# Two-layer hybrid decoder with windowed attention, spatial gating and convolutional FFN

A Trainium2 kernel in Tile, and a series of changes to it. Each change is traced through the code, then its result is given.

The kernel runs two decoder layers over 1,088 token columns (1,024 prompt and 64 sample tokens), kept feature-major in `xs` and processed in the three column ranges of `THIRDS`. `nc.sync` loads each weight unit, ScalarE and VectorE split it into float32r high and low parts, and TensorE forms each projection with these units from three products accumulated in PSUM. Nine token blocks go through the gating branch and through attention, where prompt blocks hold their scores in `comb`, use a sink in the softmax denominator and combine the current and previous block's values, while block 8 attends to the caches. PSUM is eight banks, four under tag `mm` and four under tag `at`, and the SBUF tiles taken with `big` rotate through 18 slots of tag `b`. Tile generates the semaphores from tile accesses, and `after` adds issue-order edges that keep some loads behind the attention work.

## The inputs

The reference program's inputs, by name, type and shape:

~~~text
x_prompt: float32 [1, 1024, 1024]
x_sample: float32 [8, 8, 1024]
cache_k: float32 [2, 8, 128, 2, 64]
cache_v: float32 [2, 8, 128, 2, 64]
cache_conv: float32 [2, 8, 2, 5632]
c_prompt: float32 [1, 1024]
c_sample: float32 [8, 1024]
w_ada: float32 [2, 1024, 6144]
b_ada: float32 [2, 6144]
g_attn: float32 [2, 1024]
w_in: float32 [2, 1024, 1792]
g_q: float32 [2, 64]
g_k: float32 [2, 64]
sinks: float32 [2, 8]
ln_g: float32 [2, 4, 128]
ln_b: float32 [2, 4, 128]
w_s: float32 [2, 4, 128, 128]
b_s: float32 [2, 4, 128]
w_out: float32 [2, 1024, 1024]
g_ffn: float32 [2, 1024]
w_ffn_in: float32 [2, 1024, 5632]
conv_w: float32 [2, 3, 5632]
conv_b: float32 [2, 5632]
w_ffn_out: float32 [2, 2816, 1024]
~~~

## The kernel

This version passes the check below.

~~~python
from contextlib import ExitStack
import concourse.bass as bass
import concourse.tile as tile
from concourse import mybir
from concourse._compat import with_exitstack
F32 = mybir.dt.float32
F32R = mybir.dt.float32r
I32 = mybir.dt.int32
AF = mybir.ActivationFunctionType
ALU = mybir.AluOpType
AX = mybir.AxisListType
PSUM = bass.MemoryType.PSUM
DRAM = bass.MemoryType.DRAM
P = 128
D = 1024
KD = D // P
NP = 1024
NSEQ = 8
DT = 8
NS = NSEQ * DT
T = NP + NS
DEPTH = 2
HD = 64
DFF = 2816
NF = DFF // P
NCH = 2 * NF
EPS = 1e-6
NEG = -1e30
MAGIC = float(0x5F3759DF)
THIRDS = ((0, 384), (384, 384), (768, 320))
NT = 9
U_ZV, U_ZU, U_QKV, U_O, U_FI, U_FO = 0, 4, 8, 14, 22, 66
NUNIT = 88
C_ID, C_ONE, C_CUR, C_MCUR, C_MPRV, C_BLK, C_COS, C_SIN = 0, 128, 256, 384, 512, 640, 704, 848
NCST = 992
L_BADA, L_GA, L_GF, L_CW, L_CB, L_GQ, L_GK, L_SINK, L_SINKS = 0, 48, 56, 64, 196, 240, 304, 368, 376
NLC = 380
@with_exitstack
def hybrid_decoder_kernel(
    ctx: ExitStack,
    tc: tile.TileContext,
    x_t, w, w_ada, c_t, cst, lc, ws, ln, bs, cache_k, cache_v, smask, halo,
    y, o_kp, o_vp, o_cp, o_ks, o_vs, o_g, o_cs,
):
    nc = tc.nc
    cp = ctx.enter_context(tc.tile_pool(name="cp", bufs=1))
    wp = ctx.enter_context(tc.tile_pool(name="wp", bufs=1))
    hp = ctx.enter_context(tc.tile_pool(name="hp", bufs=1))
    bp = ctx.enter_context(tc.tile_pool(name="bp", bufs=1))
    sp = ctx.enter_context(tc.tile_pool(name="sp", bufs=2))
    ps = ctx.enter_context(tc.tile_pool(name="ps", bufs=4, space=PSUM))
    dp = ctx.enter_context(tc.tile_pool(name="dp", bufs=1, space=DRAM))
    NB = 18
    def big(shape, dt, nm):
        return bp.tile(shape, dt, tag="b", name=nm, bufs=NB)
    def bank(tag, nm):
        return ps.tile([P, 512], F32, tag=tag, name=nm, bufs=4)
    def after(inst, prev):
        tc.add_manual_dep(
            inst.ins, prev.ins.name,
            mybir.DependencyInfo(mybir.DependencyClass.NoSync, mybir.DependencyReason.DATA),
            reason="issue order")
    cs = cp.tile([P, NCST], F32, name="cs")
    ident = cs[:, C_ID:C_ID + P]
    ones = cs[:, C_ONE:C_ONE + P]
    mcur = cs[:, C_MCUR:C_MCUR + P]
    mprv = cs[:, C_MPRV:C_MPRV + P]
    cos_t = cs[:, C_COS:C_COS + 144].rearrange("p (j d) -> p j d", d=16)
    sin_t = cs[:, C_SIN:C_SIN + 144].rearrange("p (j d) -> p j d", d=16)
    cact = cp.tile([P, KD, 32], F32, name="cact")
    nc.sync.dma_start(out=cact, in_=c_t)
    nc.scalar.activation(out=cact, in_=cact, func=AF.Silu)
    nc.sync.dma_start(out=cs, in_=cst)
    lcs = {}
    mods = {}
    def load_lc(l):
        lcs[l] = cp.tile([P, NLC], F32, tag="lc", name=f"lc{l}", bufs=2)
        nc.sync.dma_start(out=lcs[l], in_=lc[l])
        mods[l] = cp.tile([P, 48, 9], F32, tag="mod", name=f"mod{l}", bufs=2)
    def ada(l, q, use_big=False):
        pm = bank("at", f"ada{l}{q}")
        for k in range(KD):
            if use_big:
                raw = big([P, 1024], F32, f"rb{l}{q}{k}")
            else:
                raw = wp.tile([P, 1024], F32, tag="raw", name=f"ra{l}{q}{k}", bufs=2)
            nc.sync.dma_start(out=raw, in_=w_ada[l, q, k])
            for j in range(4):
                nc.tensor.matmul(pm[32 * j:32 * j + 32, :256], lhsT=cact[:, k, :],
                                 rhs=raw[:, 256 * j:256 * j + 256],
                                 start=(k == 0), stop=(k == KD - 1))
        sb = sp.tile([P, 256], F32, tag="adasb", name=f"adasb{l}{q}", bufs=1)
        nc.vector.tensor_copy(sb, pm[:, :256])
        pt = bank("at", f"adat{l}{q}")
        for i in range(2):
            nc.tensor.transpose(pt[:, i * P:(i + 1) * P], sb[:, i * P:(i + 1) * P], ident)
        out = mods[l][:, 8 * q:8 * q + 8, :].rearrange("p (j i) t -> p i j t", i=2)
        src = pt[:, :256].rearrange("p (i j t) -> p i j t", i=2, j=4)[:, :, :, :9]
        b = lcs[l][:, L_BADA + 8 * q:L_BADA + 8 * q + 8].rearrange("p (j i) -> p i j", i=2)
        for i in range(2):
            nc.vector.tensor_tensor(out=out[:, i], in0=src[:, i],
                                    in1=b[:, i].unsqueeze(2).to_broadcast([P, 4, 9]), op=ALU.add)
    def unit(l, u):
        raw = wp.tile([P, 1024], F32, tag="raw", name=f"r{l}_{u}", bufs=2)
        nc.sync.dma_start(out=raw, in_=w[l, u])
        wh = wp.tile([P, 1024], F32R, tag="wh", name=f"wh{l}_{u}", bufs=6)
        wl = wp.tile([P, 1024], F32R, tag="wl", name=f"wl{l}_{u}", bufs=6)
        nc.scalar.activation(out=wh, in_=raw, func=AF.Copy)
        nc.vector.tensor_tensor(out=wl, in0=raw, in1=wh.bitcast(F32), op=ALU.subtract)
        return wh, wl
    def rsq(out, x, n, nm):
        y0 = sp.tile([P, n], F32, tag=f"ry{n}", name=f"ry{nm}", bufs=1)
        t0 = sp.tile([P, n], F32, tag=f"rt{n}", name=f"rt{nm}", bufs=1)
        nc.vector.tensor_scalar(out=y0.bitcast(I32), in0=x.bitcast(I32), scalar1=1, scalar2=None,
                                op0=ALU.logical_shift_right)
        nc.vector.tensor_scalar(out=y0.bitcast(I32), in0=y0.bitcast(I32), scalar1=-1.0, scalar2=MAGIC,
                                op0=ALU.mult, op1=ALU.add)
        for i in range(3):
            nc.vector.tensor_tensor(out=t0, in0=y0, in1=y0, op=ALU.mult)
            nc.vector.scalar_tensor_tensor(out=t0, in0=t0, scalar=-0.5, in1=x, op0=ALU.mult, op1=ALU.mult)
            nc.vector.scalar_tensor_tensor(out=out if i == 2 else y0, in0=t0, scalar=1.5, in1=y0,
                                           op0=ALU.add, op1=ALU.mult)
    def split(h, lo, x):
        nc.scalar.activation(out=h, in_=x, func=AF.Copy)
        nc.vector.tensor_tensor(out=lo, in0=x, in1=h.bitcast(F32), op=ALU.subtract)
    def h_tiles(t, nm):
        n = THIRDS[t][1]
        tag = "2" if t == 2 else ""
        bufs = 1 if t == 2 else 2
        hh = hp.tile([P, KD, n], F32R, tag="hh" + tag, name=f"hh{nm}{t}", bufs=bufs)
        hl = hp.tile([P, KD, n], F32R, tag="hl" + tag, name=f"hl{nm}{t}", bufs=bufs)
        return hh, hl
    def square_add(acc, xm, t, m, nm):
        o, n = THIRDS[t]
        if m == 0:
            nc.scalar.activation(out=acc[:, o:o + n], in_=xm[:, o:o + n], func=AF.Square)
        else:
            sq = sp.tile([P, 384], F32, tag="nsq", name=f"nsq{nm}{t}{m}", bufs=2)
            nc.scalar.activation(out=sq[:, :n], in_=xm[:, o:o + n], func=AF.Square)
            nc.vector.tensor_tensor(out=acc[:, o:o + n], in0=acc[:, o:o + n], in1=sq[:, :n], op=ALU.add)
    def norm(l, t, xs, acc, goff, qsh, qsc, nm):
        o, n = THIRDS[t]
        A = norm_scale(l, goff, qsc, nm) if t == 0 else norm_a[0]
        norm_a[0] = A
        sh = mods[l][:, 8 * qsh:8 * qsh + 8, :]
        pt = bank("at", f"nrm{nm}{t}")
        nj = (n + P - 1) // P
        ms = sp.tile([P, 3], F32, tag="ms", name=f"ms{nm}{t}")
        rr = sp.tile([P, 3], F32, tag="rr", name=f"rr{nm}{t}")
        for j in range(nj):
            m = min(P, n - j * P)
            nc.tensor.matmul(pt[:m, j:j + 1], lhsT=acc[:, o + j * P:o + j * P + m], rhs=ones[:, :1],
                             start=True, stop=True)
        if n < nj * P:
            nc.vector.memset(ms, 1.0)
            nc.vector.tensor_scalar(out=ms[:, :nj - 1], in0=pt[:, :nj - 1], scalar1=1.0 / D, scalar2=EPS,
                                    op0=ALU.mult, op1=ALU.add)
            m = n - (nj - 1) * P
            nc.vector.tensor_scalar(out=ms[:m, nj - 1:nj], in0=pt[:m, nj - 1:nj], scalar1=1.0 / D,
                                    scalar2=EPS, op0=ALU.mult, op1=ALU.add)
        else:
            nc.vector.tensor_scalar(out=ms, in0=pt[:, :nj], scalar1=1.0 / D, scalar2=EPS,
                                    op0=ALU.mult, op1=ALU.add)
        rsq(rr, ms, 3, f"n{nm}{t}")
        rb = bank("at", f"nrb{nm}{t}")
        for j in range(nj):
            m = min(P, n - j * P)
            dg = sp.tile([P, P], F32, tag="dg", name=f"dg{nm}{t}{j}", bufs=2)
            nc.vector.tensor_scalar(out=dg, in0=ident, scalar1=rr[:, j:j + 1], scalar2=None, op0=ALU.mult)
            nc.tensor.matmul(rb[:, j * P:j * P + m], lhsT=ones, rhs=dg[:, :m], start=True, stop=True)
        hh, hl = h_tiles(t, nm)
        np_ = min(n, NP - o)
        for k in range(KD):
            hf = big([P, 384], F32, f"hf{nm}{t}{k}")
            nc.vector.tensor_tensor(out=hf[:, :n], in0=xs[k][:, o:o + n], in1=rb[:, :n], op=ALU.mult)
            nc.vector.tensor_scalar(out=hf[:, :np_], in0=hf[:, :np_], scalar1=A[:, k, :1],
                                    scalar2=sh[:, k, :1], op0=ALU.mult, op1=ALU.add)
            if np_ < n:
                v = hf[:, np_:n].rearrange("p (s i) -> p s i", i=DT)
                nc.vector.tensor_tensor(out=v, in0=v, in1=A[:, k, 1:].unsqueeze(2).to_broadcast([P, NSEQ, DT]),
                                        op=ALU.mult)
                nc.vector.tensor_tensor(out=v, in0=v, in1=sh[:, k, 1:].unsqueeze(2).to_broadcast([P, NSEQ, DT]),
                                        op=ALU.add)
            split(hh[:, k, :], hl[:, k, :], hf[:, :n])
        return hh, hl
    norm_a = [None]
    def norm_scale(l, goff, qsc, nm):
        A = sp.tile([P, KD, 9], F32, tag="A", name=f"A{nm}", bufs=2)
        nc.vector.scalar_tensor_tensor(
            out=A, in0=mods[l][:, 8 * qsc:8 * qsc + 8, :], scalar=1.0,
            in1=lcs[l][:, goff:goff + 8].unsqueeze(2).to_broadcast([P, KD, 9]), op0=ALU.add, op1=ALU.mult)
        return A
    def residual(l, t, xm, pt, q, m, nm):
        o, n = THIRDS[t]
        g = mods[l][:, 8 * q + m, :]
        np_ = min(n, NP - o)
        nc.vector.scalar_tensor_tensor(out=xm[:, o:o + np_], in0=pt[:, :np_], scalar=g[:, :1],
                                       in1=xm[:, o:o + np_], op0=ALU.mult, op1=ALU.add)
        if np_ < n:
            tmp = sp.tile([P, NSEQ, DT], F32, tag="res", name=f"res{nm}{m}")
            nc.vector.tensor_tensor(out=tmp, in0=pt[:, np_:n].rearrange("p (s i) -> p s i", i=DT),
                                    in1=g[:, 1:].unsqueeze(2).to_broadcast([P, NSEQ, DT]), op=ALU.mult)
            xv = xm[:, NP:].rearrange("p (s i) -> p s i", i=DT)
            nc.vector.tensor_tensor(out=xv, in0=xv, in1=tmp, op=ALU.add)
    def mm3(pt, lh, ll, rh, rl, first, last):
        nc.tensor.matmul(pt, lhsT=lh, rhs=rh, start=first, stop=False)
        nc.tensor.matmul(pt, lhsT=lh, rhs=rl, start=False, stop=False)
        nc.tensor.matmul(pt, lhsT=ll, rhs=rh, start=False, stop=last)
    def chunk3(pts, wh, wl, k, rh, rl, first, last, thirds=(0, 1, 2)):
        for lhsT, r, f, e in ((wh, rh, first, False), (wh, rl, False, False), (wl, rh, False, last)):
            for t in thirds:
                n = THIRDS[t][1]
                nc.tensor.matmul(pts[t][:, :n], lhsT=lhsT, rhs=r[t][:, k, :], start=f, stop=e)
    tags = ["mm", "at"]
    load_lc(0)
    xs = []
    for m in range(KD):
        xm = big([P, T], F32, f"x0_{m}")
        nc.sync.dma_start(out=xm, in_=x_t[m])
        xs.append(xm)
    ada(0, 1, True)
    ada(0, 0, True)
    acc = big([P, T], F32, "acc0")
    for t in range(3):
        for m in range(KD):
            square_add(acc, xs[m], t, m, "i")
    for l in range(DEPTH):
        L = lcs[l]
        if l + 1 < DEPTH:
            load_lc(l + 1)
        if l > 0:
            xd = dp.tile([KD, P, T], F32, tag="xd", name=f"xd{l}")
            for m in range(KD):
                nc.sync.dma_start(out=xd[m], in_=xs[m])
            x_src = xd
        else:
            x_src = x_t
        h = [norm(l, t, xs, acc, L_GA, 0, 1, f"a{l}") for t in range(3)]
        HH = [a for a, _ in h]
        HL = [b for _, b in h]
        def htile(j):
            t = min(j // 3, 2)
            o = (960 if j == 8 else j * P) - THIRDS[t][0]
            return t, o
        wst = big([P, 4, P], F32, f"ws{l}")
        nc.sync.dma_start(out=wst, in_=ws[l, :, :, :P])
        wsb = big([P, 4, NS], F32, f"wsb{l}")
        nc.sync.dma_start(out=wsb, in_=ws[l, :, :, P:])
        nc.vector.tensor_tensor(out=wst, in0=wst, in1=mcur.unsqueeze(1).to_broadcast([P, 4, P]), op=ALU.mult)
        nc.vector.tensor_tensor(out=wsb, in0=wsb,
                                in1=cs[:, C_BLK:C_BLK + NS].unsqueeze(1).to_broadcast([P, 4, NS]), op=ALU.mult)
        lnt = big([P, 2, 512], F32, f"ln{l}")
        nc.sync.dma_start(out=lnt, in_=ln[l])
        bst = big([P, 4, P + NS], F32, f"bs{l}")
        nc.sync.dma_start(out=bst, in_=bs[l])
        zb = [big([P, T], F32, f"zb{l}_{g}") for g in range(4)]
        uz = [unit(l, U_ZV + i) for i in range(4)]
        for j in range(NT):
            t, o = htile(j)
            pt = bank("mm", f"zv{l}_{j}")
            for k in range(KD):
                wh = uz[k // 2][0].rearrange("p (k n) -> p k n", k=2)[:, k % 2]
                wl = uz[k // 2][1].rearrange("p (k n) -> p k n", k=2)[:, k % 2]
                mm3(pt, HH[t][:, k, o:o + P], HL[t][:, k, o:o + P], wh, wl, k == 0, k == KD - 1)
            gz = big([P, 4, P], F32, f"gz{l}_{j}")
            nc.scalar.activation(out=gz, in_=pt.rearrange("p (g w) -> p g w", g=4), func=AF.Gelu_apprx_tanh)
            st = sp.tile([P, 4, 6], F32, tag="bst", name=f"bst{l}_{j}")
            mv = sp.tile([P, 4, 2], F32, tag="bmv", name=f"bmv{l}_{j}")
            for g in range(4):
                nc.vector.bn_stats(out=st[:, g], in_=gz[:, g])
                nc.vector.bn_aggr(out=mv[:, g], in_=st[:, g])
            vr = sp.tile([P, 4], F32, tag="vr", name=f"vr{l}_{j}")
            rs = sp.tile([P, 4], F32, tag="rs", name=f"rs{l}_{j}")
            nc.vector.tensor_scalar(out=vr, in0=mv[:, :, 1], scalar1=EPS, scalar2=None, op0=ALU.add)
            rsq(rs, vr, 4, f"z{l}_{j}")
            for g in range(4):
                nc.vector.tensor_scalar(out=gz[:, g], in0=gz[:, g], scalar1=mv[:, g, :1], scalar2=rs[:, g:g + 1],
                                        op0=ALU.subtract, op1=ALU.mult)
            gf = gz.rearrange("p g w -> p (g w)")
            nc.vector.tensor_tensor(out=gf, in0=gf, in1=lnt[:, 0], op=ALU.mult)
            nc.vector.tensor_tensor(out=gf, in0=gf, in1=lnt[:, 1], op=ALU.add)
            pz = bank("at", f"z{l}_{j}")
            n = P if j < 8 else NS
            for g in range(4):
                nc.tensor.matmul(pz[:, g * n:g * n + n], lhsT=gz[:, g],
                                 rhs=wst[:, g] if j < 8 else wsb[:, g], start=True, stop=True)
            for g in range(4):
                nc.vector.tensor_tensor(out=zb[g][:, j * P:j * P + n], in0=pz[:, g * n:g * n + n],
                                        in1=bst[:, g, :P] if j < 8 else bst[:, g, P:], op=ALU.add)
            if j == 8:
                nc.sync.dma_start(out=o_g[l], in_=gf[64:])
        for g in range(4):
            wh, wl = unit(l, U_ZU + g)
            pts = [bank(tags[g % 2], f"zu{l}_{g}{t}") for t in range(3)]
            for k in range(KD):
                chunk3(pts, wh[:, k * P:(k + 1) * P], wl[:, k * P:(k + 1) * P], k, HH, HL, k == 0, k == KD - 1)
            gu = big([P, T], F32, f"gu{l}_{g}")
            for t, (o, n) in enumerate(THIRDS):
                nc.scalar.activation(out=gu[:, o:o + n], in_=pts[t][:, :n], func=AF.Gelu_apprx_tanh)
                nc.vector.tensor_tensor(out=zb[g][:, o:o + n], in0=zb[g][:, o:o + n], in1=gu[:, o:o + n],
                                        op=ALU.mult)
        if l == 0:
            for q in (2, 3, 4, 5):
                ada(0, q)
        uq = [unit(l, U_QKV + i) for i in range(6)]
        mixs = [None] * 3
        kpair = {}
        kpt = [None]
        va = big([P, 8, P], F32, f"va{l}")
        vt = {j: va[:, j] for j in range(8)}
        ablk = {}
        gqk = (L[:, L_GQ:L_GQ + HD], L[:, L_GK:L_GK + HD])
        def new_pair(b):
            if b % 2 == 0:
                kpt[0] = big([P, 2, 2, 256], F32R, f"kp{l}_{b}")
            kpair[b] = (kpt[0][:, b % 2, 0], kpt[0][:, b % 2, 1])
        new_pair(0)
        for a in kpair[0]:
            nc.vector.memset(a[:, :P].bitcast(F32), 0.0)
        def mix_attn(t):
            o, n = THIRDS[t]
            hh, hl = mixs[t]
            for j in range(3 * t, min(3 * t + 3, NT)):
                a = ablk[j]
                oo = j * P - o
                m = P if j < 8 else NS
                split(hh[:, 0:4, oo:oo + m], hl[:, 0:4, oo:oo + m], a[:, :, :m])
        def mix_gmlp(t):
            o, n = THIRDS[t]
            hh, hl = mixs[t]
            for g in range(4):
                split(hh[:, 4 + g, :], hl[:, 4 + g, :], zb[g][:, o:o + n])
        last = None
        for j in range(NT):
            t, o = htile(j)
            pq = bank("mm", f"q{l}_{j}")
            pk = bank("mm", f"k{l}_{j}")
            for k in range(KD):
                uh, ul = uq[4 + k // 4]
                kh_ = uh.rearrange("p (k n) -> p k n", k=4)[:, k % 4]
                kl_ = ul.rearrange("p (k n) -> p k n", k=4)[:, k % 4]
                mm3(pk[:, :256], HH[t][:, k, o:o + P], HL[t][:, k, o:o + P], kh_, kl_, k == 0, k == KD - 1)
            for k in range(KD):
                uh, ul = uq[k // 2]
                qh_ = uh.rearrange("p (k n) -> p k n", k=2)[:, k % 2]
                ql_ = ul.rearrange("p (k n) -> p k n", k=2)[:, k % 2]
                mm3(pq, HH[t][:, k, o:o + P], HL[t][:, k, o:o + P], qh_, ql_, k == 0, k == KD - 1)
            sq = big([P, 10, HD], F32, f"sq{l}_{j}")
            nc.scalar.activation(out=sq[:, :8], in_=pq.rearrange("p (h d) -> p h d", d=HD), func=AF.Square)
            nc.scalar.activation(out=sq[:, 8:], in_=pk[:, :P].rearrange("p (h d) -> p h d", d=HD), func=AF.Square)
            ss = sp.tile([P, 10], F32, tag="ss", name=f"ss{l}_{j}")
            nc.vector.tensor_reduce(out=ss, in_=sq, axis=AX.X, op=ALU.add)
            nc.vector.tensor_scalar(out=ss, in0=ss, scalar1=1.0 / HD, scalar2=EPS, op0=ALU.mult, op1=ALU.add)
            qr = sp.tile([P, 10], F32, tag="qr", name=f"qr{l}_{j}")
            rsq(qr, ss, 10, f"q{l}_{j}")
            qk = sq
            for (a, b, src, gg) in ((0, 8, pq, gqk[0]), (8, 10, pk, gqk[1])):
                v = qk[:, a:b]
                nc.vector.tensor_tensor(out=v, in0=src[:, :(b - a) * HD].rearrange("p (h d) -> p h d", d=HD),
                                        in1=qr[:, a:b].unsqueeze(2).to_broadcast([P, b - a, HD]), op=ALU.mult)
                nc.vector.tensor_tensor(out=v, in0=v, in1=gg.unsqueeze(1).to_broadcast([P, b - a, HD]), op=ALU.mult)
            ta = sp.tile([P, 10, 16], F32, tag="ta", name=f"ta{l}_{j}", bufs=1)
            tb = sp.tile([P, 10, 16], F32, tag="tb", name=f"tb{l}_{j}", bufs=1)
            nc.vector.tensor_tensor(out=ta, in0=qk[:, :, :16],
                                    in1=cos_t[:, j].unsqueeze(1).to_broadcast([P, 10, 16]), op=ALU.mult)
            nc.vector.tensor_tensor(out=tb, in0=qk[:, :, :16],
                                    in1=sin_t[:, j].unsqueeze(1).to_broadcast([P, 10, 16]), op=ALU.mult)
            nc.vector.tensor_tensor(out=qk[:, :, 0:8], in0=ta[:, :, 0:8], in1=tb[:, :, 8:16], op=ALU.subtract)
            nc.vector.tensor_tensor(out=qk[:, :, 8:16], in0=ta[:, :, 8:16], in1=tb[:, :, 0:8], op=ALU.add)
            if j == 8:
                smp = big([P, 512], F32, f"smp{l}")
                vt[j] = smp[:, :P]
            v = vt[j]
            nc.scalar.activation(out=v, in_=pk[:, P:256], func=AF.Copy)
            if j == 7:
                nc.sync.dma_start(out=o_kp[l], in_=qk[:, 8:10])
                nc.sync.dma_start(out=o_vp[l], in_=v)
            if j == 8:
                nc.sync.dma_start(out=o_ks[l], in_=qk[64:, 8:10])
                nc.sync.dma_start(out=o_vs[l], in_=v[64:])
            qf = qk.rearrange("p h d -> p (h d)")
            pkt = bank("at", f"kt{l}_{j}")
            nc.tensor.transpose(pkt[:, :P], qf[:, 512:640], ident)
            pqt = bank("at", f"qt{l}_{j}")
            for c in range(4):
                nc.tensor.transpose(pqt[:, c * P:(c + 1) * P], qf[:, c * P:(c + 1) * P], ident)
            if j < 8:
                kh, kl = kpair[j]
                split(kh[:, P:], kl[:, P:], pkt[:, :P])
                if j < 7:
                    new_pair(j + 1)
                    nc.scalar.activation(out=kpair[j + 1][0][:, :P], in_=kh[:, P:].bitcast(F32), func=AF.Copy)
                    nc.vector.tensor_copy(kpair[j + 1][1][:, :P], kl[:, P:].bitcast(F32))
                qt = big([P, 2, 512], F32R, f"qth{l}_{j}")
                split(qt[:, 0], qt[:, 1], pqt)
                comb = big([P, 8, P], F32, f"cb{l}_{j}")
                for cc in range(2):
                    pss = [bank("at", f"s{l}_{j}{cc}{g}") for g in range(2)]
                    for c in (2 * cc, 2 * cc + 1):
                        q = slice(c * P, (c + 1) * P)
                        for a, b, f, e in ((0, kh, True, False), (0, kl, False, False), (1, kh, False, True)):
                            for g in range(2):
                                r = slice(64 * g, 64 * g + 64)
                                nc.tensor.matmul(pss[g][:, 256 * (c % 2):256 * (c % 2) + 256], lhsT=qt[r, a, q],
                                                 rhs=b[r], start=f, stop=e)
                    for g in range(2):
                        sv = pss[g].rearrange("p (c b j) -> p c b j", c=2, b=2)
                        cv = comb[:, 4 * g + 2 * cc:4 * g + 2 * cc + 2]
                        if j > 0:
                            nc.scalar.activation(out=cv, in_=sv[:, :, 0], func=AF.Copy)
                        else:
                            nc.vector.memset(cv, NEG)
                        nc.vector.copy_predicated(
                            cv, cs[:, C_CUR:C_CUR + P].bitcast(I32).unsqueeze(1).to_broadcast([P, 2, P]), sv[:, :, 1])
                mx = sp.tile([P, 8], F32, tag="mx", name=f"mx{l}_{j}")
                nc.vector.tensor_reduce(out=mx, in_=comb, axis=AX.X, op=ALU.max)
                sink = L[:, L_SINK:L_SINK + 8]
                rows, nr, width = comb, 8, P
            else:
                kts = smp[:, P:2 * P]
                nc.scalar.activation(out=kts, in_=pkt[:, :P], func=AF.Copy)
                qsv = smp[:, 2 * P:]
                qts = qsv.rearrange("p (s c i) -> p s c i", s=8, c=4)
                nc.vector.tensor_copy(
                    qts, pqt.rearrange("p (c t) -> p c t", c=4)[:, :, 64:].rearrange("p c (s i) -> p s c i", i=DT))
                sm = big([P, 2, 256], F32, f"sm{l}")
                after(nc.sync.dma_start(out=sm, in_=smask), last)
                ck = big([P, NSEQ, P], F32, f"ck{l}")
                after(nc.sync.dma_start(out=ck, in_=cache_k[l]), last)
                cv_ = big([P, NSEQ, P], F32, f"cv{l}")
                after(nc.sync.dma_start(out=cv_, in_=cache_v[l]), last)
                comb = big([P, 4, 256], F32, f"cb{l}_{j}")
                for g in range(2):
                    r = slice(64 * g, 64 * g + 64)
                    psc = bank("at", f"ss{l}_{g}")
                    for hf in range(2):
                        for s in range(4):
                            sq_ = hf * 4 + s
                            nc.tensor.matmul(psc[32 * s:32 * s + 32, 256 * hf:256 * hf + P],
                                             lhsT=qsv[r, 32 * sq_:32 * sq_ + 32], rhs=ck[r, sq_],
                                             start=True, stop=True, tile_position=(64 * g, 32 * s))
                        nc.tensor.matmul(psc[:, 256 * hf + P:256 * hf + 256], lhsT=qsv[r, P * hf:P * hf + P],
                                         rhs=kts[r], start=True, stop=True)
                    nc.vector.tensor_tensor(out=comb[:, 2 * g:2 * g + 2],
                                            in0=psc.rearrange("p (h n) -> p h n", h=2), in1=sm, op=ALU.add)
                mx = sp.tile([P, 4], F32, tag="mx4", name=f"mx{l}_{j}")
                nc.vector.tensor_reduce(out=mx, in_=comb, axis=AX.X, op=ALU.max)
                sink = L[:, L_SINKS:L_SINKS + 4]
                rows, nr, width = comb, 4, 256
            ng = sp.tile([P, nr], F32, tag=f"ng{nr}", name=f"ng{l}_{j}")
            nc.vector.scalar_tensor_tensor(out=ng, in0=mx, scalar=HD ** -0.5, in1=sink, op0=ALU.mult, op1=ALU.max)
            es = sp.tile([P, nr], F32, tag=f"es{nr}", name=f"es{l}_{j}")
            nc.vector.tensor_tensor(out=es, in0=sink, in1=ng, op=ALU.subtract)
            nc.vector.tensor_scalar(out=ng, in0=ng, scalar1=-1.0, scalar2=None, op0=ALU.mult)
            nc.scalar.activation(out=es, in_=es, func=AF.Exp)
            sums = sp.tile([P, nr], F32, tag=f"sums{nr}", name=f"sums{l}_{j}")
            for i in range(nr):
                nc.scalar.activation(out=rows[:, i], in_=rows[:, i], func=AF.Exp, bias=ng[:, i:i + 1],
                                     scale=HD ** -0.5, accum_out=sums[:, i:i + 1])
            nc.vector.tensor_tensor(out=sums, in0=sums, in1=es, op=ALU.add)
            nc.vector.reciprocal(out=sums, in_=sums)
            nc.vector.tensor_tensor(out=rows, in0=rows, in1=sums.unsqueeze(2).to_broadcast([P, nr, width]),
                                    op=ALU.mult)
            if j % 2 == 0:
                abt = big([P, 2, 4, P], F32, f"ab{l}_{j}")
            ab = abt[:, j % 2]
            ablk[j] = ab
            pav = bank("at", f"av{l}_{j}")
            if j < 8:
                for g in range(2):
                    r = slice(64 * g, 64 * g + 64)
                    ptr = bank("at", f"pt{l}_{j}{g}")
                    for c in range(4):
                        nc.tensor.transpose(ptr[:, c * P:(c + 1) * P], comb[:, 4 * g + c], ident)
                    pc = big([P, 2, 512], F32, f"pc{l}_{j}{g}")
                    for i, mk in ((0, mcur), (1, mprv)):
                        if i == 1 and j == 0:
                            continue
                        nc.vector.tensor_tensor(out=pc[:, i].rearrange("p (c q) -> p c q", c=4),
                                                in0=ptr.rearrange("p (c q) -> p c q", c=4),
                                                in1=mk.unsqueeze(1).to_broadcast([P, 4, P]), op=ALU.mult)
                    nc.tensor.matmul(pav[r, :], lhsT=vt[j][:, r], rhs=pc[:, 0], start=True, stop=(j == 0))
                    if j > 0:
                        nc.tensor.matmul(pav[r, :], lhsT=vt[j - 1][:, r], rhs=pc[:, 1], start=False, stop=True)
                last = nc.scalar.activation(out=ab, in_=pav.rearrange("p (c q) -> p c q", c=4), func=AF.Copy)
            else:
                for hf in range(2):
                    ptr = bank("at", f"pts{l}_{hf}")
                    pc = big([P, 4, P], F32, f"pcs{l}_{hf}")
                    for g in range(2):
                        for i in range(2):
                            e = 2 * g + i
                            nc.tensor.transpose(ptr[:, e * P:e * P + P], comb[:, 2 * g + hf, i * P:i * P + P], ident)
                    nc.scalar.activation(out=pc, in_=ptr.rearrange("p (e q) -> p e q", e=4), func=AF.Copy)
                    for g in range(2):
                        r = slice(64 * g, 64 * g + 64)
                        nc.tensor.matmul(pav[r, P * hf:P * hf + P], lhsT=vt[j][:, r], rhs=pc[:, 2 * g + 1],
                                         start=True, stop=False)
                        for s in range(4):
                            nc.tensor.matmul(pav[r, P * hf + 32 * s:P * hf + 32 * s + 32],
                                             lhsT=cv_[:, 4 * hf + s, r], rhs=pc[:, 2 * g, 32 * s:32 * s + 32],
                                             start=False, stop=(s == 3))
                av = pav[:, :256].rearrange("p (s c i) -> p c s i", c=4, i=DT)
                for c in range(4):
                    last = nc.scalar.activation(out=ab[:, c, :NS].rearrange("p (s i) -> p s i", i=DT), in_=av[:, c],
                                                func=AF.Copy)
            if j % 3 == 2:
                t3 = j // 3
                mixs[t3] = h_tiles(t3, f"m{l}")
                mix_attn(t3)
                mix_gmlp(t3)
        MH = [a for a, _ in mixs]
        ML = [b for _, b in mixs]
        xs = []
        acc = None
        units = []
        def out_m(m, thirds, wh, wl):
            pts = {t: bank(tags[(m + (t if len(thirds) == 1 else 0)) % 2], f"o{l}_{m}{t}") for t in thirds}
            for k in range(KD):
                chunk3(pts, wh[:, k * P:(k + 1) * P], wl[:, k * P:(k + 1) * P], k, MH, ML, k == 0, k == KD - 1,
                       thirds)
            for t in thirds:
                residual(l, t, xs[m], pts[t], 2, m, f"o{l}")
                square_add(acc, xs[m], t, m, f"o{l}")
        acc = big([P, T], F32, f"acco{l}")
        for m in range(KD):
            xm = big([P, T], F32, f"x{l}m{m}")
            after(nc.sync.dma_start(out=xm, in_=x_src[m]), last)
            xs.append(xm)
        for m in range(4):
            wh, wl = unit(l, U_O + m)
            out_m(m, (0, 1, 2), wh, wl)
        units = [unit(l, U_O + m) for m in range(4, 8)]
        h = []
        for t in range(3):
            for m in range(4, 8):
                out_m(m, (t,), *units[m - 4])
            h.append(norm(l, t, xs, acc, L_GF, 3, 4, f"f{l}"))
        HH = [a for a, _ in h]
        HL = [b for _, b in h]
        hb = big([P, NCH * 18], F32, f"hal{l}")
        hal = [hb[:, i * NF * 16:(i + 1) * NF * 16].rearrange("p (f s j) -> p f s j", f=NF, s=NSEQ) for i in range(2)]
        ncp = hb[:, NCH * 16:].rearrange("p (c j) -> p c j", j=2)
        for i in range(2):
            nc.sync.dma_start(out=hal[i], in_=halo[l, i])
        prods = {}
        def ffn_in(f):
            res = []
            for i in range(2):
                wh, wl = unit(l, U_FI + 2 * f + i)
                ch = i * NF + f
                pts = [bank(tags[i], f"f{l}_{f}{i}{t}") for t in range(3)]
                for k in range(KD):
                    chunk3(pts, wh[:, k * P:(k + 1) * P], wl[:, k * P:(k + 1) * P], k, HH, HL, k == 0, k == KD - 1)
                raw = big([P, NP], F32, f"hu{l}_{f}{i}")
                rs = sp.tile([P, NSEQ, 2 + DT], F32, tag="hus", name=f"hus{l}_{f}{i}", bufs=2)
                nc.gpsimd.tensor_copy(rs[:, :, :2], hal[i][:, f])
                for t, (o, n) in enumerate(THIRDS):
                    np_ = min(n, NP - o)
                    nc.scalar.activation(out=raw[:, o:o + np_], in_=pts[t][:, :np_], func=AF.Copy)
                    if np_ < n:
                        nc.scalar.activation(out=rs[:, :, 2:], in_=pts[t][:, np_:n].rearrange("p (s i) -> p s i", i=DT),
                                             func=AF.Copy)
                nc.gpsimd.tensor_copy(ncp[:, ch], raw[:, NP - 2:])
                nc.gpsimd.tensor_copy(hal[i][:, f], rs[:, :, DT:])
                a = big([P, T], F32, f"cv{l}_{f}{i}")
                w0, w1, w2 = (L[:, L_CW + j * NCH + ch:L_CW + j * NCH + ch + 1] for j in range(3))
                cb = L[:, L_CB + ch:L_CB + ch + 1]
                asv = a[:, NP:].rearrange("p (s i) -> p s i", i=DT)
                nc.scalar.activation(out=a[:, :NP], in_=raw, func=AF.Identity, scale=w2, bias=cb)
                nc.scalar.activation(out=asv, in_=rs[:, :, 2:], func=AF.Identity, scale=w2, bias=cb)
                for sh, wt in ((1, w1), (2, w0)):
                    nc.vector.scalar_tensor_tensor(out=a[:, sh:NP], in0=raw[:, :NP - sh], scalar=wt,
                                                   in1=a[:, sh:NP], op0=ALU.mult, op1=ALU.add)
                    nc.vector.scalar_tensor_tensor(out=asv, in0=rs[:, :, 2 - sh:2 - sh + DT], scalar=wt, in1=asv,
                                                   op0=ALU.mult, op1=ALU.add)
                if i == 0:
                    nc.scalar.activation(out=a, in_=a, func=AF.Silu)
                res.append(a)
            nc.vector.tensor_tensor(out=res[1], in0=res[0], in1=res[1], op=ALU.mult)
            prods[f] = res[1]
        def ffn_split(f):
            ph = big([P, 1, T], F32R, f"ph{l}_{f}")
            pl = big([P, 1, T], F32R, f"pl{l}_{f}")
            split(ph[:, 0], pl[:, 0], prods[f])
            prods[f] = (ph, pl)
        def ffn_out_m(m, fs, us, thirds):
            pts = {t: bank(tags[(m + (t if len(thirds) == 1 else 0)) % 2], f"y{l}_{fs[0]}{m}{t}") for t in thirds}
            for i, f in enumerate(fs):
                ph, pl = prods[f]
                rh = [ph[:, :, o:o + n] for o, n in THIRDS]
                rl = [pl[:, :, o:o + n] for o, n in THIRDS]
                wh, wl = us[i]
                chunk3(pts, wh[:, m * P:(m + 1) * P], wl[:, m * P:(m + 1) * P], 0, rh, rl, i == 0, i == len(fs) - 1,
                       thirds)
            for t in thirds:
                residual(l, t, xs[m], pts[t], 5, m, f"y{l}{fs[0]}")
        def ffn_out(fs):
            for f in fs:
                ffn_split(f)
            us = [unit(l, U_FO + f) for f in fs]
            for m in range(KD):
                ffn_out_m(m, fs, us, (0, 1, 2))
        for f in range(NF):
            ffn_in(f)
            if f % 2 == 0 and 2 <= f < NF - 1:
                ffn_out((f - 2, f - 1))
            if l + 1 < DEPTH and f >= 4 and f % 2 == 1 and f < 16:
                ada(l + 1, (f - 5) // 2)
        ffn_out((NF - 2,))
        ffn_split(NF - 1)
        us = [unit(l, U_FO + NF - 1)]
        if l + 1 < DEPTH:
            acc = big([P, T], F32, f"accn{l}")
        for t, (o, n) in enumerate(THIRDS):
            for m in range(KD):
                ffn_out_m(m, (NF - 1,), us, (t,))
                if l + 1 < DEPTH:
                    square_add(acc, xs[m], t, m, f"n{l}")
                else:
                    nc.sync.dma_start(out=y[m, :, o:o + n], in_=xs[m][:, o:o + n])
        nc.sync.dma_start(out=o_cp[l], in_=ncp)
        for i in range(2):
            nc.sync.dma_start(out=o_cs[l, i], in_=hal[i])
def _consts(np):
    c = np.zeros((P, NCST), np.float32)
    i = np.arange(P)
    c[:, C_ID:C_ID + P] = np.eye(P)
    c[:, C_ONE:C_ONE + P] = 1.0
    c[:, C_CUR:C_CUR + P] = i[None, :] <= i[:, None]
    c[:, C_MCUR:C_MCUR + P] = i[:, None] <= i[None, :]
    c[:, C_MPRV:C_MPRV + P] = i[:, None] > i[None, :]
    s, q = np.divmod(np.arange(NS), DT)
    r = i[:, None] - 64
    c[:, C_BLK:C_BLK + NS] = (r >= 0) & (r // DT == s[None, :]) & (r % DT <= q[None, :])
    pos = np.concatenate([np.arange(1024), 4096 + np.tile(np.arange(DT), NSEQ)]).astype(np.float32)
    inv = (np.float32(500000.0) ** (-np.arange(0, 16, 2, dtype=np.float32) / np.float32(16))).astype(np.float32)
    ang = pos[:, None] * inv[None, :]
    for off, fn in ((C_COS, np.cos), (C_SIN, np.sin)):
        v = fn(ang).astype(np.float32)
        v = np.concatenate([v, v], axis=1)
        for j in range(NT):
            st = 960 if j == 8 else j * P
            c[:, off + 16 * j:off + 16 * j + 16] = v[st:st + P]
    m = np.full((P, 2, 256), NEG, np.float32)
    for hf in range(2):
        for p in range(P):
            sq, ii = hf * 4 + p // 32, p % DT
            m[p, hf, ii + 1:P] = 0.0
            m[p, hf, P + 64 + sq * DT:P + 64 + sq * DT + ii + 1] = 0.0
    return c, m
_OUTS = [
    ("y", (KD, P, T)), ("kp", (DEPTH, P, P)), ("vp", (DEPTH, P, P)), ("cp", (DEPTH, P, NCH, 2)),
    ("ks", (DEPTH, NS, P)), ("vs", (DEPTH, NS, P)), ("g", (DEPTH, NS, 512)),
    ("cs", (DEPTH, 2, P, NF, NSEQ, 2)),
]
def kernel(**inputs):
    import numpy as np
    import concourse.bacc as _bacc
    import concourse.tile as _tile
    from concourse.bass_utils import run_bass_kernel_spmd as _run
    a = {k: np.asarray(v) for k, v in inputs.items()}
    cst, smask = _consts(np)
    def feat(v):
        v = v.reshape(v.shape[:-1] + (v.shape[-1] // P, P))
        return np.moveaxis(v, -1, 0)
    x = np.concatenate([a["x_prompt"].reshape(NP, D), a["x_sample"].reshape(NS, D)], axis=0)
    x_t = x.T.reshape(KD, P, T)
    c = np.concatenate([a["c_prompt"], a["c_sample"]], axis=0)
    c_t = np.zeros((P, KD, 32), np.float32)
    c_t[:, :, :9] = c.T.reshape(KD, P, 9).transpose(1, 0, 2)
    w = np.empty((DEPTH, NUNIT, P, 1024), np.float32)
    hperm = np.array([g * 4 + cc for cc in range(4) for g in range(2)])
    for l in range(DEPTH):
        wi = a["w_in"][l].reshape(KD, P, -1)
        wq = wi[:, :, :512].reshape(KD, P, 8, HD)[:, :, hperm].reshape(KD, P, 512)
        wkv = wi[:, :, 512:768]
        wu = wi[:, :, 768:1280]
        wv = wi[:, :, 1280:]
        for i in range(4):
            w[l, U_ZV + i] = wv[2 * i:2 * i + 2].transpose(1, 0, 2).reshape(P, 1024)
            w[l, U_ZU + i] = wu[:, :, i * P:(i + 1) * P].transpose(1, 0, 2).reshape(P, 1024)
            w[l, U_QKV + i] = wq[2 * i:2 * i + 2].transpose(1, 0, 2).reshape(P, 1024)
        for i in range(2):
            w[l, U_QKV + 4 + i] = wkv[4 * i:4 * i + 4].transpose(1, 0, 2).reshape(P, 1024)
        wo = a["w_out"][l]
        wo = np.concatenate([wo[:512].reshape(8, HD, D)[hperm].reshape(512, D), wo[512:]], axis=0)
        wo = wo.reshape(KD, P, KD, P)
        for m in range(KD):
            w[l, U_O + m] = wo[:, :, m].transpose(1, 0, 2).reshape(P, 1024)
        wf = a["w_ffn_in"][l].reshape(KD, P, NCH, P)
        for f in range(NF):
            for i in range(2):
                w[l, U_FI + 2 * f + i] = wf[:, :, i * NF + f].transpose(1, 0, 2).reshape(P, 1024)
            w[l, U_FO + f] = a["w_ffn_out"][l, f * P:(f + 1) * P]
    w_ada = a["w_ada"].reshape(DEPTH, KD, P, 6, 1024).transpose(0, 3, 1, 2, 4)
    lc = np.zeros((DEPTH, P, NLC), np.float32)
    for l in range(DEPTH):
        lc[l, :, L_BADA:L_BADA + 48] = feat(a["b_ada"][l])
        lc[l, :, L_GA:L_GA + 8] = feat(a["g_attn"][l])
        lc[l, :, L_GF:L_GF + 8] = feat(a["g_ffn"][l])
        lc[l, :, L_CW:L_CW + 3 * NCH] = feat(a["conv_w"][l]).reshape(P, 3 * NCH)
        lc[l, :, L_CB:L_CB + NCH] = feat(a["conv_b"][l])
        lc[l, :, L_GQ:L_GQ + HD] = a["g_q"][l]
        lc[l, :, L_GK:L_GK + HD] = a["g_k"][l]
        lc[l, :, L_SINK:L_SINK + 8] = a["sinks"][l]
        for e in range(4):
            lc[l, :, L_SINKS + e] = a["sinks"][l][(e // 2) * 4 + (np.arange(P) // DT) % 4]
    ws = np.zeros((DEPTH, P, 4, P + NS), np.float32)
    ws[..., :P] = a["w_s"].transpose(0, 3, 1, 2)
    ws[..., P:] = np.tile(a["w_s"][:, :, :DT, :DT].transpose(0, 3, 1, 2), (1, P // DT, 1, NSEQ))
    ln = np.stack([a["ln_g"].reshape(DEPTH, 512), a["ln_b"].reshape(DEPTH, 512)], axis=1)
    ln = np.broadcast_to(ln[:, None], (DEPTH, P, 2, 512))
    bs = np.concatenate([a["b_s"], np.tile(a["b_s"][:, :, :DT], (1, 1, NSEQ))], axis=2)
    bs = np.broadcast_to(bs[:, None], (DEPTH, P, 4, P + NS))
    ck = a["cache_k"].reshape(DEPTH, NSEQ, P, P).transpose(0, 3, 1, 2)
    cv = a["cache_v"].reshape(DEPTH, NSEQ, P, P).transpose(0, 2, 1, 3)
    halo = a["cache_conv"].reshape(DEPTH, NSEQ, 2, 2, NF, P).transpose(0, 3, 5, 4, 1, 2)
    ins = [("x_t", x_t), ("w", w), ("w_ada", w_ada), ("c_t", c_t), ("cst", cst), ("lc", lc), ("ws", ws), ("ln", ln),
           ("bs", bs), ("cache_k", ck), ("cache_v", cv), ("smask", smask), ("halo", halo)]
    nc = _bacc.Bacc("TRN2", target_bir_lowering=False, num_devices=1, dynamic_dma_scratch_size=1024)
    arrays, args = {}, []
    for name, v in ins:
        v = np.ascontiguousarray(v)
        arrays[f"in_{name}"] = v
        args.append(nc.dram_tensor(f"in_{name}", v.shape, mybir.dt.from_np(v.dtype), kind="ExternalInput").ap())
    for name, shape in _OUTS:
        args.append(nc.dram_tensor(f"out_{name}", shape, F32, kind="ExternalOutput").ap())
    with _tile.TileContext(nc) as tc:
        hybrid_decoder_kernel(tc, *args)
    r = _run(nc, [arrays], core_ids=[0]).results[0]
    o = {name: np.asarray(r[f"out_{name}"]) for name, _ in _OUTS}
    yy = o["y"].reshape(D, T).T
    kv = (DEPTH, 1, P, 2, HD)
    skv = (DEPTH, NSEQ, DT, 2, HD)
    return (
        np.ascontiguousarray(yy[:NP]).reshape(1, NP, D),
        np.ascontiguousarray(yy[NP:]).reshape(NSEQ, DT, D),
        o["kp"].reshape(kv), o["vp"].reshape(kv),
        np.ascontiguousarray(o["cp"].transpose(0, 3, 2, 1)).reshape(DEPTH, 1, 2, 2 * DFF),
        o["ks"].reshape(skv), o["vs"].reshape(skv),
        o["g"].reshape(DEPTH, NSEQ, DT, 512),
        np.ascontiguousarray(o["cs"].transpose(0, 4, 5, 1, 3, 2)).reshape(DEPTH, NSEQ, 2, 2 * DFF),
    )
~~~

## The check

Each version is built for the chip and then run in the instruction-level simulator with its race detector on. The run must end, and the outputs must be finite and agree with the reference within bounds. A version can fail by a data race (a PSUM bank conflict among them), a semaphore race, a deadlock, NaN or inf, wrong values, a read of memory that it has not written, or a refusal by the build. The simulator fills memory that was never written with NaN and refuses most reads of bytes that still belong to an earlier tile. Tile gives a tile its slot at its first write; tiles of one tag take their slots in the order in which the code first writes them, while other ready work may be reordered; a deadlock over slots is found when the kernel is built.

## Change 1, to the kernel above

~~~diff
--- before.py
+++ after.py
@@ -703,9 +703,9 @@
         lc[l, :, L_CB:L_CB + NCH] = feat(a["conv_b"][l])
         lc[l, :, L_GQ:L_GQ + HD] = a["g_q"][l]
         lc[l, :, L_GK:L_GK + HD] = a["g_k"][l]
-        lc[l, :, L_SINK:L_SINK + 8] = a["sinks"][l]
+        lc[l, :, L_SINK:L_SINK + 8] = a["sinks"][l][hperm]
         for e in range(4):
-            lc[l, :, L_SINKS + e] = a["sinks"][l][(e // 2) * 4 + (np.arange(P) // DT) % 4]
+            lc[l, :, L_SINKS + e] = a["sinks"][l][(e % 2) * 4 + (np.arange(P) // DT) % 4]
     ws = np.zeros((DEPTH, P, 4, P + NS), np.float32)
     ws[..., :P] = a["w_s"].transpose(0, 3, 1, 2)
     ws[..., P:] = np.tile(a["w_s"][:, :, :DT, :DT].transpose(0, 3, 1, 2), (1, P // DT, 1, NSEQ))
~~~

The change reorders the host-side sink constants, permuting the `L_SINK` columns of `lc` by `hperm` and indexing the `L_SINKS` columns by `e % 2` instead of `e // 2`. Two things are to be checked: whether each `L_SINK` column holds the sink of the head in the same row of `comb`, and whether each `L_SINKS` column matches the group of its row in the sample block's `comb`.

`hperm` is `[0, 4, 1, 5, 2, 6, 3, 7]`, and the score loop writes `cv = comb[:, 4 * g + 2 * cc:4 * g + 2 * cc + 2]`, so `comb` row `4 * g + c` holds group `g`, chunk `c`. The query weights are permuted by `hperm`, which puts head `4 * g + c` on partitions `64 * g` to `64 * g + 63` of chunk `c`. Row i is therefore head i. After the diff, column 1 of `sink` holds head 4's sink, column 2 head 1's, column 3 head 5's; only columns 0 and 7 keep their own.

In block 8, `comb[:, 2 * g:2 * g + 2]` receives the two halves of group `g`, so row `e` belongs to group `e // 2`. Its partition `32 * s + 8 * c + i` is head `4 * g + c`. With `(e % 2) * 4`, row 1 (group 0) gets group 1's sinks and row 2 (group 1) gets group 0's.

`es` is the exponential of `sink` minus `ng` and is added to `sums`, whose reciprocal scales every row. Six of eight prompt heads and two of four sample rows are divided by a denominator that holds another head's sink.

Verdict: it gives wrong values.

Result: the version gave wrong values.

~~~text
output 0 (1, 1024, 1024): relative error 2.211e-02 (under 2e-2 is asked for); farthest at (0, 5, 993): 1.1139482259750366 for -2.9219179153442383
output 1 (8, 8, 1024): relative error 1.600e-01 (under 2e-2 is asked for); farthest at (2, 6, 207): -3.216229200363159 for 1.0913710594177246
output 2 (2, 1, 128, 2, 64): relative error 1.924e-03 (under 2e-2 is asked for); farthest at (1, 0, 118, 0, 42): -17.60927391052246 for -18.03573989868164
output 3 (2, 1, 128, 2, 64): relative error 1.789e-03 (under 2e-2 is asked for); farthest at (1, 0, 118, 0, 3): -0.11921215802431107 for -0.17674532532691956
output 4 (2, 1, 2, 5632): relative error 8.553e-04 (under 2e-2 is asked for); farthest at (1, 0, 0, 5041): 3.3613102436065674 for 3.3455283641815186
[cut]
~~~

## Change 2, to the kernel above

~~~diff
--- before.py
+++ after.py
@@ -471,7 +471,7 @@
                     r = slice(64 * g, 64 * g + 64)
                     ptr = bank("at", f"pt{l}_{j}{g}")
                     for c in range(4):
-                        nc.tensor.transpose(ptr[:, c * P:(c + 1) * P], comb[:, 4 * g + c], ident)
+                        nc.tensor.transpose(ptr[:, c * P:(c + 1) * P], comb[:, 2 * c + g], ident)
                     pc = big([P, 2, 512], F32, f"pc{l}_{j}{g}")
                     for i, mk in ((0, mcur), (1, mprv)):
                         if i == 1 and j == 0:
~~~

The change makes the probability transposes of the prompt blocks read row `2 * c + g` of `comb` instead of row `4 * g + c`. Two things are to be checked: whether row `2 * c + g` of `comb` is where the score loop puts group `g`, chunk `c`, and whether each `pc` block meets the `vt` columns `r` of its own key group in `pav`.

The score loop fills `pss[g]` from `qt[r, a, q]` with `q` chunk `c`, then stores it in `cv = comb[:, 4 * g + 2 * cc:4 * g + 2 * cc + 2]`. Group `g`, chunk `c` therefore sits in row `4 * g + c`. The changed transpose reads row `2 * c + g`: rows 0, 2, 4, 6 for group 0 and rows 1, 3, 5, 7 for group 1. The wanted rows are 0, 1, 2, 3 and 4, 5, 6, 7. Only (g 0, c 0) and (g 1, c 3) agree.

The two halves of each `pc` are then multiplied by `vt[j][:, r]` and, for `j` above 0, `vt[j - 1][:, r]`, the value columns of group `g`. For `g` 0, chunks 2 and 3 carry the probabilities of heads 4 and 6, which attended to group 1's keys; for `g` 1, chunks 0 and 1 carry heads 1 and 3 of group 0.

`pav[r, :]` chunk `c` is read downstream as head `4 * g + c`, since the host orders the rows of `wo` by `hperm`. Six of eight heads in every prompt block are wrong. Block 8 transposes `comb[:, 2 * g + hf, ...]`, which the diff leaves alone.

Verdict: it gives wrong values.

Result: the version gave wrong values.

~~~text
output 0 (1, 1024, 1024): relative error 3.542e-01 (under 2e-2 is asked for); farthest at (0, 689, 993): -3.6908023357391357 for 9.814550399780273
output 1 (8, 8, 1024): relative error 1.967e-06 (under 2e-2 is asked for); farthest at (3, 7, 379): 8.91504955291748 for 8.915139198303223
output 2 (2, 1, 128, 2, 64): relative error 1.866e-01 (under 2e-2 is asked for); farthest at (1, 0, 9, 0, 25): -2.7447845935821533 for 10.062060356140137
output 3 (2, 1, 128, 2, 64): relative error 1.844e-01 (under 2e-2 is asked for); farthest at (1, 0, 11, 1, 17): -0.8154267072677612 for 0.4481836259365082
output 4 (2, 1, 2, 5632): relative error 2.167e-01 (under 2e-2 is asked for); farthest at (1, 0, 1, 3358): -5.592101097106934 for -2.4356541633605957
[cut]
~~~

## Change 3, to the kernel above

~~~diff
--- before.py
+++ after.py
@@ -394,24 +394,20 @@
                 qt = big([P, 2, 512], F32R, f"qth{l}_{j}")
                 split(qt[:, 0], qt[:, 1], pqt)
                 comb = big([P, 8, P], F32, f"cb{l}_{j}")
-                for cc in range(2):
-                    pss = [bank("at", f"s{l}_{j}{cc}{g}") for g in range(2)]
-                    for c in (2 * cc, 2 * cc + 1):
-                        q = slice(c * P, (c + 1) * P)
-                        for a, b, f, e in ((0, kh, True, False), (0, kl, False, False), (1, kh, False, True)):
-                            for g in range(2):
-                                r = slice(64 * g, 64 * g + 64)
-                                nc.tensor.matmul(pss[g][:, 256 * (c % 2):256 * (c % 2) + 256], lhsT=qt[r, a, q],
-                                                 rhs=b[r], start=f, stop=e)
+                for c in range(4):
+                    psc = bank("at", f"s{l}_{j}{c}")
                     for g in range(2):
-                        sv = pss[g].rearrange("p (c b j) -> p c b j", c=2, b=2)
-                        cv = comb[:, 4 * g + 2 * cc:4 * g + 2 * cc + 2]
-                        if j > 0:
-                            nc.scalar.activation(out=cv, in_=sv[:, :, 0], func=AF.Copy)
-                        else:
-                            nc.vector.memset(cv, NEG)
-                        nc.vector.copy_predicated(
-                            cv, cs[:, C_CUR:C_CUR + P].bitcast(I32).unsqueeze(1).to_broadcast([P, 2, P]), sv[:, :, 1])
+                        r = slice(64 * g, 64 * g + 64)
+                        mm3(psc[:, 256 * g:256 * g + 256], qt[r, 0, c * P:(c + 1) * P], qt[r, 1, c * P:(c + 1) * P],
+                            kh[r], kl[r], True, True)
+                    sv = psc.rearrange("p (g b j) -> p g b j", g=2, b=2)
+                    cv = comb[:, 2 * c:2 * c + 2]
+                    if j > 0:
+                        nc.scalar.activation(out=cv, in_=sv[:, :, 0], func=AF.Copy)
+                    else:
+                        nc.vector.memset(cv, NEG)
+                    nc.vector.copy_predicated(
+                        cv, cs[:, C_CUR:C_CUR + P].bitcast(I32).unsqueeze(1).to_broadcast([P, 2, P]), sv[:, :, 1])
                 mx = sp.tile([P, 8], F32, tag="mx", name=f"mx{l}_{j}")
                 nc.vector.tensor_reduce(out=mx, in_=comb, axis=AX.X, op=ALU.max)
                 sink = L[:, L_SINK:L_SINK + 8]
@@ -430,19 +426,20 @@
                 cv_ = big([P, NSEQ, P], F32, f"cv{l}")
                 after(nc.sync.dma_start(out=cv_, in_=cache_v[l]), last)
                 comb = big([P, 4, 256], F32, f"cb{l}_{j}")
-                for g in range(2):
-                    r = slice(64 * g, 64 * g + 64)
-                    psc = bank("at", f"ss{l}_{g}")
-                    for hf in range(2):
+                for hf in range(2):
+                    psc = bank("at", f"ss{l}_{hf}")
+                    for g in range(2):
+                        r = slice(64 * g, 64 * g + 64)
                         for s in range(4):
                             sq_ = hf * 4 + s
-                            nc.tensor.matmul(psc[32 * s:32 * s + 32, 256 * hf:256 * hf + P],
+                            nc.tensor.matmul(psc[32 * s:32 * s + 32, 256 * g:256 * g + P],
                                              lhsT=qsv[r, 32 * sq_:32 * sq_ + 32], rhs=ck[r, sq_],
                                              start=True, stop=True, tile_position=(64 * g, 32 * s))
-                        nc.tensor.matmul(psc[:, 256 * hf + P:256 * hf + 256], lhsT=qsv[r, P * hf:P * hf + P],
+                        nc.tensor.matmul(psc[:, 256 * g + P:256 * g + 256], lhsT=qsv[r, P * hf:P * hf + P],
                                          rhs=kts[r], start=True, stop=True)
-                    nc.vector.tensor_tensor(out=comb[:, 2 * g:2 * g + 2],
-                                            in0=psc.rearrange("p (h n) -> p h n", h=2), in1=sm, op=ALU.add)
+                    nc.vector.tensor_tensor(out=comb[:, 2 * hf:2 * hf + 2],
+                                            in0=psc.rearrange("p (g n) -> p g n", g=2),
+                                            in1=sm[:, hf:hf + 1].to_broadcast([P, 2, 256]), op=ALU.add)
                 mx = sp.tile([P, 4], F32, tag="mx4", name=f"mx{l}_{j}")
                 nc.vector.tensor_reduce(out=mx, in_=comb, axis=AX.X, op=ALU.max)
                 sink = L[:, L_SINKS:L_SINKS + 4]
@@ -471,7 +468,7 @@
                     r = slice(64 * g, 64 * g + 64)
                     ptr = bank("at", f"pt{l}_{j}{g}")
                     for c in range(4):
-                        nc.tensor.transpose(ptr[:, c * P:(c + 1) * P], comb[:, 4 * g + c], ident)
+                        nc.tensor.transpose(ptr[:, c * P:(c + 1) * P], comb[:, 2 * c + g], ident)
                     pc = big([P, 2, 512], F32, f"pc{l}_{j}{g}")
                     for i, mk in ((0, mcur), (1, mprv)):
                         if i == 1 and j == 0:
@@ -490,7 +487,7 @@
                     for g in range(2):
                         for i in range(2):
                             e = 2 * g + i
-                            nc.tensor.transpose(ptr[:, e * P:e * P + P], comb[:, 2 * g + hf, i * P:i * P + P], ident)
+                            nc.tensor.transpose(ptr[:, e * P:e * P + P], comb[:, 2 * hf + g, i * P:i * P + P], ident)
                     nc.scalar.activation(out=pc, in_=ptr.rearrange("p (e q) -> p e q", e=4), func=AF.Copy)
                     for g in range(2):
                         r = slice(64 * g, 64 * g + 64)
@@ -703,9 +700,9 @@
         lc[l, :, L_CB:L_CB + NCH] = feat(a["conv_b"][l])
         lc[l, :, L_GQ:L_GQ + HD] = a["g_q"][l]
         lc[l, :, L_GK:L_GK + HD] = a["g_k"][l]
-        lc[l, :, L_SINK:L_SINK + 8] = a["sinks"][l]
+        lc[l, :, L_SINK:L_SINK + 8] = a["sinks"][l][hperm]
         for e in range(4):
-            lc[l, :, L_SINKS + e] = a["sinks"][l][(e // 2) * 4 + (np.arange(P) // DT) % 4]
+            lc[l, :, L_SINKS + e] = a["sinks"][l][(e % 2) * 4 + (np.arange(P) // DT) % 4]
     ws = np.zeros((DEPTH, P, 4, P + NS), np.float32)
     ws[..., :P] = a["w_s"].transpose(0, 3, 1, 2)
     ws[..., P:] = np.tile(a["w_s"][:, :, :DT, :DT].transpose(0, 3, 1, 2), (1, P // DT, 1, NSEQ))
~~~

The change lays `comb` out with the group index innermost, computes both groups' scores into one `psc` bank, and reorders the sinks to match. Two things are to be checked: whether both groups' matmuls into one `psc` bank leave each other's accumulated columns intact, and whether every writer and reader of `comb`, including `sink` and `sm`, uses the same row order in prompt and sample blocks.

Each prompt chunk now takes one `psc = bank("at", f"s{l}_{j}{c}")`. `mm3` for `g` 0 writes columns 0:256 with its stationary operand on partitions 0–63; `mm3` for `g` 1 writes 256:512 from partitions 64–127. Group 0 issues its third product before group 1's `start=True`, which clears written bits and not data, so accumulation alone would survive.

The two operands are different row tiles, however. The Trainium skill's TensorE page has such matmuls running concurrently, with starts a few nanoseconds apart, and its PSUM page leaves it to software to order two row tiles that write one bank and quadrant. Group 0's last matmul and group 1's first follow directly on TensorE, each 256 columns wide over all 128 partitions of the same bank. Issue order staggers them without separating their writes: a collision at `j` 0, `c` 0, and a hardware error on the chip too.

The row order is consistent: prompt rows are `2 * c + g`, sample rows `2 * hf + g`, and `sink`, `sm` and the transposes match. Block 8's `psc` mixes row tiles likewise, but `j` 0 comes first.

Verdict: it fails with a data race.

Result: the version failed with a data race.

~~~text
PsumBankConflict: PSUM bank conflict (core 0): PE WRITE(s0_00_1880) and the earlier PE WRITE(s0_00_1880) both use PSUM bank 0, partitions 0-31, and nothing orders them: the earlier instruction is PE instruction #867 and engine PE is only synchronized with PE instructions through #855. PSUM collision: two Tensor Engine matmuls from different row tiles (stationary operands at SBUF partitions 0 and 64, tiling mode 64x128) write the same PSUM bank quadrant (partitions 0-127 and 0-127) without ordering. The PE array runs different row tiles of one tiling mode concurrently; on trn2 this is NRT error 1004 (PSUM_COLLISION) at 4 or more fp32 columns per matmul and silently wrong sums at 1-2 columns. Order the two with a semaphore wait, or put them on different banks. (neuron-cc's scheduler fences such pairs, in a pass concourse does not run; Tile serializes the accesses to each PSUM bank.)
[cut]
~~~
